# A change to a kernel

A Trainium2 kernel in raw Bass. Each change is traced through the code before it is run; then its result is given, and at the end why.

## The inputs

From the reference program:

~~~python
D_MODEL = 1024
BATCH = 1
SEQ = 256
DEPTH = 1
HEAD_DIM = 64
NSA_HEADS = 8
NSA_GROUPS = 2
NSA_HPG = NSA_HEADS // NSA_GROUPS
CMP_LEN = 32
CMP_STRIDE = 16
CMP_HIDDEN = 256
SEL_BLOCK = 64
SEL_TOPN = 16
WINDOW = 512
SB_HEADS = 8
Q_BLOCK = 128
ROPE_THETA = 10000.0
PEER_HEADS = 8
PEER_NKEYS = 128
PEER_N_EXPERTS = PEER_NKEYS * PEER_NKEYS
PEER_QDIM = 256
PEER_TOPK = 16
PEER_CHUNK = 128
EPS = 1e-6
NEG = -1e30
NSA_W = NSA_HEADS * HEAD_DIM
KV_W = NSA_GROUPS * HEAD_DIM
SB_W = SB_HEADS * HEAD_DIM
IN_WIDTH = NSA_W + 6 * KV_W + 3 * NSA_HEADS + 3 * SB_W + 2 * D_MODEL
kernel_name = "hybrid_nsa_stickbreaking_peer_block"
_drawn_inputs = setup_inputs
def setup_inputs(seed: int = 0) -> dict:
    key = jax.random.key(seed)
    ks = jax.random.split(key, 20)
    f = jnp.float32
    nrm = lambda k, shape, sc: jax.random.normal(k, shape, f) * sc
    L = DEPTH
    return {
        "x": nrm(ks[0], (BATCH, SEQ, D_MODEL), 1.0),
        "norm1_g": 1.0 + nrm(ks[1], (L, D_MODEL), 0.02),
        "w_in": nrm(ks[2], (L, D_MODEL, IN_WIDTH), D_MODEL ** -0.5),
        "q_norm_g": 1.0 + nrm(ks[3], (L, HEAD_DIM), 0.02),
        "k_norm_g": 1.0 + nrm(ks[4], (L, 3, HEAD_DIM), 0.02),
        "cmp_pos_k": nrm(ks[5], (L, CMP_LEN, HEAD_DIM), 0.1),
        "cmp_pos_v": nrm(ks[6], (L, CMP_LEN, HEAD_DIM), 0.1),
        "cmp_k_w1": nrm(ks[7], (L, CMP_LEN * HEAD_DIM, CMP_HIDDEN), (CMP_LEN * HEAD_DIM) ** -0.5),
        "cmp_k_w2": nrm(ks[8], (L, CMP_HIDDEN, HEAD_DIM), CMP_HIDDEN ** -0.5),
        "cmp_v_w1": nrm(ks[9], (L, CMP_LEN * HEAD_DIM, CMP_HIDDEN), (CMP_LEN * HEAD_DIM) ** -0.5),
        "cmp_v_w2": nrm(ks[10], (L, CMP_HIDDEN, HEAD_DIM), CMP_HIDDEN ** -0.5),
        "w_branch_nsa": nrm(ks[11], (L, NSA_W, D_MODEL), NSA_W ** -0.5),
        "w_branch_sb": nrm(ks[12], (L, SB_W, D_MODEL), SB_W ** -0.5),
        "w_out": nrm(ks[13], (L, D_MODEL, D_MODEL), D_MODEL ** -0.5),
        "norm2_g": 1.0 + nrm(ks[14], (L, D_MODEL), 0.02),
        "peer_w_query": nrm(ks[15], (L, D_MODEL, PEER_HEADS * PEER_QDIM), D_MODEL ** -0.5),
        "peer_subkeys": nrm(ks[16], (L, 2, PEER_NKEYS, PEER_QDIM // 2), (PEER_QDIM // 2) ** -0.5),
        "peer_u": nrm(ks[17], (L, PEER_N_EXPERTS, D_MODEL), D_MODEL ** -0.5),
        "peer_v": nrm(ks[18], (L, PEER_N_EXPERTS, D_MODEL), 0.5),
    }
def setup_inputs(seed=0):
    import zlib
    import numpy as np
    out = dict(_drawn_inputs(seed))
    spreads = {}
    factors = {'q_norm_g': 4.612, 'k_norm_g': 5.526, 'cmp_pos_k': 2.995}
    for name, (base, spread) in spreads.items():
        noise = np.random.default_rng([zlib.crc32(name.encode()), seed]).standard_normal(out[name].shape)
        drawn = base * np.exp(spread * noise) if base else spread * noise
        out[name] = __import__('jax').numpy.asarray(drawn.astype(out[name].dtype))
    for name, factor in factors.items():
        out[name] = (out[name] * factor).astype(out[name].dtype)
    return out
~~~

## The kernel

This version passes the check below. Parts that the changes do not touch are left out, as marked.

~~~python
from contextlib import ExitStack
import numpy as np
import concourse.bass as bass
from concourse import mybir
F32 = mybir.dt.float32
F32R = mybir.dt.float32r
U32 = mybir.dt.uint32
ALU = mybir.AluOpType
ACT = mybir.ActivationFunctionType
AXX = mybir.AxisListType.X
P = 128
D = 1024
T = 256
TB = T // P
KT = D // P
HD = 64
NH = 8
NG = 2
NC_ = (T - 32) // 16 + 1
CL = 32
CH = 256
TOPK = 16
NK = 128
NBLK = 128
EPS = 1e-6
NEG = -1e30
SCALE = 0.125
T_KC, T_VC = 0, 1
T_KV, T_Q = (2, 3, 4, 5), (10, 11, 12, 13)
T_W1 = (6, 7, 8, 9, 14, 15, 16, 17)
T_QSB, T_KSB = 18, 22
T_VSB = 26
T_GATE = 30
T_BR = 46
T_WQ = 62
N_PRE = 78
N_ALL = N_PRE + 2 * NBLK
RING = 4
SPLIT = 3
UNROLL = 12
WARM = 3
ROUTER = 62
NGRP = T // 4
HALF = NBLK // 2
EARLY = 7
TILES_KEYS, TILES_PAIRS = 14, 25
TILES_NUMBERS = ROUTER - 2 - TILES_KEYS - TILES_PAIRS
PARAMS = dict(g2=8, qg=64, kgc=64, kgs=128, posk=16, posv=16, w2k=128, w2v=128, subk=256, gw=192)
CONSTS = dict(cos=128, sin=128, cosc=64, sinc=64, tri=128, ones=128, mask=384 + 2 * NC_, msb=384, hasc=1, fold=32)
KEPT = dict(ident=128, iota=128, iota16=16, g1=8)
def offsets(table):
    out, at = {}, 0
    for k, n in table.items():
        out[k] = (at, n)
        at += n
    return out, at
PAR, NPAR = offsets(PARAMS)
CST, NCST = offsets(CONSTS)
KEP, NKEP = offsets(KEPT)
def build(nc, x_d, wpre_d, u_d, v_d, par_d, cst_d, kep_d, out_d):
    with ExitStack() as ctx:
        def sb(name, shape, dt=F32):
            return ctx.enter_context(nc.sbuf_tensor(name, shape, dt))
        def sem(name):
            return ctx.enter_context(nc.semaphore(name))
        bank = [ctx.enter_context(nc.psum_tensor(f"bank{i}", [P, 512], F32)) for i in range(8)]
        u_bank = (bank[5], bank[3], bank[4])
        q_bank = [(bank[a], bank[b]) for a, b in ((1, 2), (4, 5), (1, 2), (4, 5), (1, 2), (0, 3), (4, 5), (1, 2))]
        big = sb("big", [P, NBLK * T])
# ... lines 70 to 74 left out
        auxh = sb("auxh", [P, SPLIT * T], F32R)
        auxl = sb("auxl", [P, SPLIT * T], F32R)
        kep = sb("kep", [P, NKEP])
        eT = sb("eT", [P, 3, T])
        gw2 = sb("gw2", [P, T, 2], F32R)
        same = sb("same", [P, 2, 4, HALF])
        oneA = sb("oneA", [P, 2, 4, 2, HALF], F32R)
        gsum = sb("gsum", [P, HALF, 4])
        oneB = sb("oneB", [P, 2, 4, P], F32R)
        flatA, flatB = (oneA[:, :, :, :, :].rearrange("p q t r k -> p (q t r k)"),
                        oneB[:, :, :, :].rearrange("p q t k -> p (q t k)"))
        flatG = gw2[:, :, :].rearrange("p t r -> p (t r)")
        ohi = [flat[:, z * T:(z + 1) * T] for flat, n in ((flatB, 4), (auxh, 3), (flatG, 1)) for z in range(n)]
        olo = [flat[:, z * T:(z + 1) * T] for flat, n in ((flatA, 4), (auxl, 3)) for z in range(n)] + [flatG[:, T:2 * T]]
        out_parts = ((0, 4, flatB, flatA), (4, 3, auxh[:, :], auxl[:, :]), (7, 1, flatG[:, 0:T], flatG[:, T:2 * T]))
        mixh, mixl = xhi[:, 0:2, :], xlo[:, 0:2, :]
# ... lines 91 to 96 left out
        at = [0]
        def carve(n, start=None):
            if start is not None:
                at[0] = start
            a = at[0]
            at[0] += n
            assert at[0] <= NBLK * T
            return big[:, a:a + n]
# ... lines 105 to 107 left out
        def pv(k):
            a, n = PAR[k]
            return par[:, a:a + n]
        def cv_(k):
            a, n = CST[k]
            return cst[:, a:a + n]
        ident = kep[:, KEP["ident"][0]:KEP["ident"][0] + P]
        iota = kep[:, KEP["iota"][0]:KEP["iota"][0] + P]
        iota16 = kep[:, KEP["iota16"][0]:KEP["iota16"][0] + 16]
        g1 = kep[:, KEP["g1"][0]:KEP["g1"][0] + 8]
        xs = carve(TB * D).rearrange("p (b d) -> p b d", b=TB)
        st = carve(64)
        eps = carve(1)
        gcq, gsq = (carve(128).rearrange("p (b d) -> p b d", b=2) for _ in range(2))
        gck, gsk = (carve(256).rearrange("p (b s d) -> p b s d", b=2, s=2) for _ in range(2))
        gcc, gsc = carve(64), carve(64)
        nrm_at = at[0]
# ... lines 125 to 164 left out
        caf, cbf = carve(256), carve(256)
        i1f, i2f = carve(256), carve(256)
        gwt = carve(256)
        stg2 = [carve(256) for _ in range(2)]
        stg = [carve(256) for _ in range(4)]
        eqt = [[carve(256) for _ in range(2)] for _ in range(2)]
        key_at = tki.bitcast(U32)
        pair_row, pair_col = caf.bitcast(U32), cbf.bitcast(U32)
        smx = carve(32)
        rs2 = carve(2)
        assert at[0] <= NBLK * T
        loaded = [sem(f"tile_loaded{i}") for i in range(RING)]
        par_in = sem("par_in")
        cst_in = sem("cst_in")
        x0_in = [sem(f"x0_in{f}") for f in range(2)]
        x1_in = [sem(f"x1_in{f}") for f in range(2)]
        w1_in = [sem(f"w1_in{z}") for z in range(8)]
        kep_in = sem("kep_in")
        hi_done = sem("hi_done")
        lo_done = sem("lo_done")
        tile_used = sem("tile_used")
        dve_step = sem("dve_step")
        act_step = sem("act_step")
        N = {}
        def S(name):
            if name not in N:
                N[name] = sem(name)
            return N[name]
        def is_split(n):
            return n not in T_W1
        def splits(n):
            return n - sum(w < n for w in T_W1)
        def slot(n):
            return splits(n) % SPLIT
# ... lines 199 to 203 left out
        def branch_tile(i):
            return T_BR + max(2 * i - 1, 0)
        def out_tile(i):
            return T_BR + min(2 * i + 2, 15)
# ... lines 208 to 210 left out
        def each_tile(eng, count, body):
            steps = count // UNROLL
            if steps > 1:
                with eng.Fori(0, steps) as i:
                    for j in range(UNROLL):
                        body(i, j)
                for j in range(count - steps * UNROLL):
                    body(steps, j)
            else:
                for j in range(count):
                    body(0, j)
        block = ctx.enter_context(nc.Block())
        @block.sync
        def _(sp):
            for f in range(2):
                c = slice(f * 512, (f + 1) * 512)
                sp.dma_start(h[:, 0, c], x_d[0:P, c]).then_inc(x0_in[f], 16)
            for f in range(2):
                c = slice(f * 512, (f + 1) * 512)
                sp.dma_start(h[:, 1, c], x_d[P:2 * P, c]).then_inc(x1_in[f], 16)
            def load(slot, src):
                sp.dma_start(raw[:, slot, :], src).then_inc(loaded[slot], 16)
            load(0, wpre_d[0])
            load(1, wpre_d[1])
            sp.dma_start(par, par_d).then_inc(par_in, 16)
            load(2, wpre_d[2])
            sp.dma_start(cst, cst_d).then_inc(cst_in, 16)
            load(3, wpre_d[3])
            w1_between = {5: (0, 1), 10: (2,), 11: (3,), 12: (4, 5), 13: (6, 7)}
            for n in range(RING, T_QSB + RING):
                if is_split(n):
                    sp.wait_ge(lo_done, splits(n) - RING + 1)
                    load(splits(n) % RING, wpre_d[n])
                for z in w1_between.get(n, ()):
                    sp.dma_start(w1[:, z, :], wpre_d[T_W1[z]]).then_inc(w1_in[z], 16)
            def stream(src, first, at_, count):
                def one(i, j):
                    sp.wait_ge(lo_done, i * UNROLL + splits(first + at_ + j - RING + 1))
                    load(splits(first + at_ + j) % RING,
                         src[bass.ds(i * UNROLL + (at_ + j), 1)].rearrange("a p c -> (a p) c"))
                each_tile(sp, count, one)
            begin = T_QSB + RING
            stream(wpre_d, 0, begin, T_WQ + 8 - begin)
            sp.wait_ge(S("h_sum"), 2 * TB)
            for b in range(TB):
                sp.dma_start(out_d[b * P:(b + 1) * P, :], h[:, b, :]).then_inc(S("h_saved"), 16)
            stream(wpre_d, 0, T_WQ + 8, N_PRE - T_WQ - 8)
            stream(u_d, N_PRE, 0, NBLK)
            stream(v_d, N_PRE + NBLK, 0, HALF)
            sp.wait_ge(S("h_saved"), 16 * TB)
            sp.wait_ge(tile_used, N_PRE + NBLK + T // 32)
            for b in range(TB):
                sp.dma_start(h[:, b, :], out_d[b * P:(b + 1) * P, :]).then_inc(S("h_back"), 16)
            stream(v_d, N_PRE + NBLK, HALF, HALF)
            for z, (b, c, w) in enumerate(out_parts_v):
                sp.wait_ge(S("out_ready"), z + 1)
                sp.dma_start(out_d[b * P:(b + 1) * P, c:c + w], h[:, b, c:c + w]).then_inc(S("stored"), 16)
            sp.wait_ge(S("stored"), 16 * len(out_parts_v))
        @block.tensor
        def _(pe):
            def need(n):
                pe.wait_ge(hi_done, splits(n + 1))
                pe.wait_ge(lo_done, splits(n + 1))
            def tposed(n, out):
                need(n)
                s = slot(n)
                for k in range(KT):
# ... lines 278 to 281 left out
                    m = pe.matmul(out, wl, xh, start=False, stop=(k == KT - 1))
                m.then_inc(tile_used, 1)
            def two_tiles_x_high_first(n, out, low_out, m, out_m, low_out_m, x_ready, both_m=None):
                need(n)
                xx = [(xhi[:, k, :], xlo[:, k, :]) if n < T_WQ else (xqh[k], xql[k]) for k in range(KT)]
# ... lines 287 to 420 left out
            def qksb_tile(j):
                tposed(T_QSB + j, bank[(0, 3)[j // 2 % 2]][:, j % 2 * T:(j % 2 + 1) * T])
# ... lines 423 to 526 left out
            def log_sums(p):
                pe.wait_ge(S("l_masked"), p + 1)
                for i in range(2):
                    L = stick_l[:, i, :]
# ... lines 531 to 659 left out
            def u_tile(i, j, base):
                n, pair = N_PRE + base + j, (base + j) // 2
                if (base + j) % 2 == 0:
                    pe.wait_ge(S("bank45_read"), i * (UNROLL // 2) + (pair + NH - 2))
                loop_need(i, n)
                s = slot(n)
                out = u_bank[pair % 3][:, ((base + j) % 2) * T:((base + j) % 2 + 1) * T]
                for k in range(KT):
                    wh, wl = hi[:, s, k * P:(k + 1) * P], lo[:, s, k * P:(k + 1) * P]
                    pe.matmul(out, wh, xhi[:, k, :], start=(k == 0), stop=False)
                    pe.matmul(out, wh, xlo[:, k, :], start=False, stop=False)
                    m = pe.matmul(out, wl, xhi[:, k, :], start=False, stop=(k == KT - 1))
                m.then_inc(tile_used, 1)
            def g_group(i, j, base):
                g = base + j
                pe.wait_ge(S("oneA_ready"), i * UNROLL + (g + 1))
                pe.wait_ge(S("oneB_ready"), i * UNROLL + (g + 1))
                pe.wait_ge(S("bank67_read"), i * UNROLL + (g + 1))
                for t in range(4):
                    m = pe.matmul(bank[6 + g % 2][:, 2 * t * HALF:2 * (t + 1) * HALF], oneB[:, g % 2, t, :],
                                  oneA[:, g % 2, t, :, :], start=True, stop=True)
                m.then_inc(S("g_ready"), 1)
            pe.wait_ge(S("bank45_read"), NH - 1)
            pe.wait_ge(S("xn_lo"), KT)
            u_tile(0, 0, 0)
# ... lines 685 to 687 left out
            for w, src in enumerate((i1f, i2f)):
                for b in range(TB):
                    m = pe.transpose(bank[6][:, w * T + b * P:w * T + (b + 1) * P], src[:, b * P:(b + 1) * P], ident)
            m.then_inc(S("keysT"), 1)
            pe.wait_ge(S("router"), 1)
            for b in range(TB):
                m = pe.transpose(bank[7][:, b * P:(b + 1) * P], gwt[:, b * P:(b + 1) * P], ident)
            m.then_inc(S("routerT"), 1)
            for j in range(ROUTER, HALF):
                u_tile(0, j, 0)
            def g_and_u(i, j):
                g_group(i, j, 0)
                u_tile(i, j, HALF)
            each_tile(pe, NGRP, g_and_u)
            g_group(0, 0, NGRP)
            def v_tile(i, j, base, first=False, parts=None):
                n = V0 + base + j
                s, z = slot(n), n % SPLIT
                loop_need(i, n)
                if parts is None:
                    pe.wait_ge(S("wlo_done"), i * UNROLL + (base + j + 1))
                for b in range(TB):
                    if parts is not None:
                        pe.wait_ge(S("wlo_done" if b else "wlo_tokens"), base + j + 1 if b else parts)
                    c0 = z * T + b * P
                    wh, wl = auxh[:, c0:c0 + P], auxl[:, c0:c0 + P]
                    three = ((wh, hi), (wh, lo), (wl, hi))
                    for st_, (a_, w_) in enumerate(three):
                        for f in range(2):
                            m = pe.matmul(bank[2 * b + f][:, :], a_, w_[:, s, f * 512:(f + 1) * 512],
                                          start=(first and st_ == 0), stop=False, skip_group_check=True)
                m.then_inc(tile_used, 1)
            def last_two():
                for b, c, w in out_parts_v:
                    for j in (NBLK - 2, NBLK - 1):
                        n = V0 + j
                        s, z = slot(n), n % SPLIT
                        if (b, c) == (0, 0):
                            loop_need(0, n)
                            pe.wait_ge(S("wlo_done"), j + 1)
                        c0 = z * T + b * P
                        wh, wl = auxh[:, c0:c0 + P], auxl[:, c0:c0 + P]
                        for st_, (a_, w_) in enumerate(((wh, hi), (wh, lo), (wl, hi))):
                            m = pe.matmul(bank[2 * b + c // 512][:, c % 512:c % 512 + w], a_, w_[:, s, c:c + w],
                                          start=False, stop=(j == NBLK - 1 and st_ == 2), skip_group_check=True)
                    m.then_inc(S("sum_ready"), 1)
            def g_and_v(i, j):
                g_group(i, j, NGRP + 1)
                v_tile(i, j, 1)
            v_tile(0, 0, 0, first=True, parts=1)
            each_tile(pe, NGRP - 1, g_and_v)
            v_tile(0, 0, HALF, parts=2)
            each_tile(pe, HALF - 3, lambda i, j: v_tile(i, j, HALF + 1))
            last_two()
        @block.scalar
        def _(act):
            own = [0]
            def link(ins):
                own[0] += 1
                ins.then_inc(act_step, 1)
                act.wait_ge(act_step, own[0])
            def split_hi(n):
                act.wait_ge(loaded[splits(n) % RING], 16 * (splits(n) // RING + 1))
                if n >= SPLIT:
                    act.wait_ge(tile_used, slot_user(n) + 1)
                act.activation(hi[:, slot(n), :], raw[:, splits(n) % RING, :], ACT.Copy).then_inc(hi_done, 1)
            def squares(b):
                act.activation(xs[:, b, :], h[:, b, :], ACT.Square, accum_out=st[:, b:b + 1]).then_inc(S("sq"), 1)
# ... lines 756 to 759 left out
            def x_hi(k, which):
                act.wait_ge(S("xT_ready"), (which * KT + k) // 2 + 1)
                act.activation(xhi[:, k, :] if which == 0 else xqh[k], bank[4 + k // 2][:, (k % 2) * T:(k % 2 + 1) * T],
                               ACT.Copy, scale=(g1 if which == 0 else pv("g2"))[:, k:k + 1]).then_inc(S("xhi_ready"), 1)
            def xn_hi(k):
                act.wait_ge(S("xn"), k + 1)
                act.activation(xhi[:, k, :], xn[:, k % 2, :], ACT.Copy).then_inc(S("xn_hi"), 1)
            LN_EXP, GELU = "natural_log_exp_and_others", "gelu_apprx_tanh_and_others"
# ... lines 768 to 978 left out
            def loop_hi(i, n):
                act.wait_ge(loaded[splits(n) % RING], i * (16 * (UNROLL // RING)) + 16 * (splits(n) // RING + 1))
                act.wait_ge(tile_used, i * UNROLL + (n - SPLIT + 1))
                act.activation(hi[:, slot(n), :], raw[:, splits(n) % RING, :], ACT.Copy).then_inc(hi_done, 1)
            def gelu_pair(i, j, base):
                if (base + j) % 2:
                    act.wait_ge(tile_used, i * UNROLL + (N_PRE + base + j + 1))
                    act.activation(big[:, bass.ds(i * (UNROLL * T) + (base + j - 1) * T, 2 * T)],
                                   u_bank[(base + j) // 2 % 3][:, :], ACT.Gelu_apprx_tanh).then_inc(S("bank45_read"), 1)
            def squares_b(i, j, base):
                g = base + j
                if g >= 2:
                    act.wait_ge(S("g_ready"), i * UNROLL + (g - 1))
                for t in range(4):
                    i2 = eT[:, 1, bass.ds(i * (4 * UNROLL) + (4 * (g % NGRP) + t), 1)]
                    m = act.activation(oneB[:, g % 2, t, :], iota, ACT.Square, bias=i2, scale=-1.0)
                m.then_inc(S("dist_sq"), 1)
            def relu_b(i, j, base):
                g = base + j
                act.wait_ge(S("dist_sq"), i * UNROLL + (g + 1))
                act.activation(oneB[:, g % 2, :, :], oneB[:, g % 2, :, :].bitcast(F32), ACT.Relu, bias=1.0,
                               scale=-1.0).then_inc(S("oneB_ready"), 1)
            def w_hi(i, b):
                s = (V0 + b) % SPLIT
                act.activation(auxh[:, s * T:(s + 1) * T], big[:, bass.ds(i * (UNROLL * T) + b * T, T)],
                               ACT.Copy).then_inc(S("whi_done"), 1)
            def w_hi_tokens(b, tb, done):
                c0 = (V0 + b) % SPLIT * T + tb * P
                act.activation(auxh[:, c0:c0 + P], big[:, b * T + tb * P:b * T + (tb + 1) * P],
                               ACT.Copy).then_inc(S(done), 1)
# ... lines 1009 to 1011 left out
            def u_step_g(i, j):
                squares_b(i, j, 2)
                loop_hi(i, N_PRE + HALF + j + SPLIT)
                relu_b(i, j, 2)
                gelu_pair(i, j, HALF)
# ... lines 1017 to 1034 left out
                relu_b(0, j - ROUTER, 0)
                gelu_pair(0, j, 0)
            each_tile(act, HALF - 2, u_step_g)
            act.wait_ge(S("weighed"), 1 + NGRP // 2)
            w_hi_tokens(0, 0, "whi_tokens")
            loop_hi(0, N_PRE + 2 * HALF - 2 + SPLIT)
            squares_b(0, 0, NGRP)
            relu_b(0, 0, NGRP)
            act.wait_ge(S("weighed"), 1 + NGRP)
            w_hi_tokens(0, 1, "whi_done")
            for b in range(1, SPLIT - 1):
                w_hi(0, b)
            squares_b(0, 1, NGRP)
            relu_b(0, 1, NGRP)
            gelu_pair(0, HALF - 1, HALF)
            loop_hi(0, N_PRE + NBLK - 1 + SPLIT)
            def v_step_g(i, j):
                squares_b(i, j, NGRP + 2)
                w_hi(i, j + SPLIT - 1)
                relu_b(i, j, NGRP + 2)
                loop_hi(i, V0 + j + SPLIT)
            def v_step(i, j):
                loop_hi(i, V0 + HALF + j + SPLIT)
                w_hi(i, HALF + j + SPLIT)
            each_tile(act, HALF - SPLIT, v_step_g)
            squares_b(0, HALF - 1, NGRP)
            w_hi(0, HALF - 1)
            relu_b(0, HALF - 1, NGRP)
            loop_hi(0, V0 + HALF)
            loop_hi(0, V0 + HALF + 1)
            act.wait_ge(S("weighed"), 1 + NGRP + NGRP // 2)
            w_hi_tokens(HALF, 0, "whi_tokens")
            act.wait_ge(S("weighed"), 1 + 2 * NGRP)
            w_hi_tokens(HALF, 1, "whi_done")
            w_hi(0, HALF + 1)
            loop_hi(0, V0 + HALF + 2)
            w_hi(0, HALF + 2)
            each_tile(act, HALF - SPLIT, v_step)
        @block.vector
        def _(dve):
            own = [0]
            def link(ins):
                own[0] += 1
                ins.then_inc(dve_step, 1)
                dve.wait_ge(dve_step, own[0])
            def split_lo(n):
                dve.wait_ge(hi_done, splits(n + 1))
                dve.tensor_tensor(lo[:, slot(n), :], raw[:, splits(n) % RING, :], hi[:, slot(n), :].bitcast(F32),
                                  ALU.subtract).then_inc(lo_done, 1)
            def sharpen(v, y, t):
                link(dve.tensor_tensor(t, y, y, ALU.mult))
# ... lines 1086 to 1088 left out
            def var(ssq, v, y, n):
                link(dve.tensor_scalar(v, ssq, 1.0 / n, EPS, ALU.mult, ALU.add))
                dve.tensor_copy(y, v).then_inc(S("var"), 1)
            def norm_block(b):
                v, y, t = (st[:, c + b:c + b + 1] for c in (2, 8, 4))
                first, second = (st[:, 6 + 10 * b + f:7 + 10 * b + f] for f in range(2))
                dve.wait_ge(S("sq_half"), 2 * b + 1)
                dve.tensor_scalar(st[:, 12 + b:13 + b], first, 1.0 / D, EPS, ALU.mult, ALU.add).then_inc(S("part"), 1)
                dve.wait_ge(S("sq_half"), 2 * b + 2)
                dve.wait_ge(S("part"), b + 1)
# ... lines 1099 to 1181 left out
            def heads(ap_, nh):
                return ap_.rearrange("p (a d) -> p a d", a=nh)
            def per_slot(tab, p_, rep):
                return tab.unsqueeze(2).broadcast_to([p_, tab.shape[1], rep, HD])
# ... lines 1186 to 1236 left out
                       [heads(qrot[:, b, :], 8)], S("qrot") if b else None)
                if b == 0:
                    split_lo(21)
            dve.wait_ge(S("qrot"), 1)
            for n in range(22, 25):
                split_lo(n)
            dve.wait_ge(S("sqk"), 3)
            link(dve.tensor_reduce(st[0:NC_, 26:28], heads(nrm_c[0:NC_, :], 2), AXX, ALU.add))
            var(st[0:NC_, 26:28], st[0:NC_, 26:28], st[0:NC_, 24:26], HD)
            dve.wait_ge(S("rs"), 3)
            sharpen(st[0:NC_, 26:28], st[0:NC_, 24:26], st[0:NC_, 28:30])
            n, a_, b_ = (heads(z[0:NC_, 0:P], 2) for z in (nrm_n, nrm_q, nrm_b))
            kd = kcd[0:NC_, :].rearrange("p (g c) -> p g c", g=2)
# ... lines 1250 to 1389 left out
            def loop_lo(i, n):
                dve.wait_ge(hi_done, i * UNROLL + splits(n + 1))
                dve.tensor_tensor(lo[:, slot(n), :], raw[:, splits(n) % RING, :], hi[:, slot(n), :].bitcast(F32),
                                  ALU.subtract).then_inc(lo_done, 1)
# ... lines 1394 to 1450 left out
            def sum_picked(c):
                dve.wait_ge(S("picked"), 2 * (c + 1))
                for side, dst in enumerate((i1f, i2f)):
                    dve.tensor_reduce(dst[:, c * 16:c * 16 + 16], eq[c % 2][side], AXX, ALU.add).then_inc(S("key_numbers"), 1)
            for c in range(16):
                if c >= 2:
# ... lines 1457 to 1466 left out
            cv3 = cval.rearrange("p (c k) -> p c k", k=16)
            g3 = gwt.rearrange("p (c k) -> p c k", k=16)
            dve.tensor_tensor(g3, cv3, cv3[:, :, 0:1].broadcast_to([P, 16, 16]), ALU.subtract).then_inc(S("router_d"), 1)
            dve.wait_ge(S("router_exp"), 1)
            link(dve.tensor_reduce(smx[:, 0:16], g3, AXX, ALU.add))
            link(dve.reciprocal(smx[:, 16:32], smx[:, 0:16]))
            dve.tensor_tensor(g3, g3, smx[:, 16:32].unsqueeze(2).broadcast_to([P, 16, 16]), ALU.mult).then_inc(S("router"), 1)
            dve.wait_ge(S("keysT"), 1)
            dve.tensor_copy(eT[:, 0:2, :], bank[6][:, :].rearrange("p (w t) -> p w t", w=2)).then_inc(S("bank67_read"), 1)
            dve.wait_ge(S("bank67_read"), 1)
            by_block = big[:, :].rearrange("p (e t) -> p e t", t=T)
            def keys_equal(i, j, base):
                g = base + j
                e0 = 0 if g < NGRP else HALF
                if g >= 2:
                    dve.wait_ge(S("oneA_ready"), i * UNROLL + (g - 1))
                i1 = eT[:, 0, bass.ds(i * (4 * UNROLL) + 4 * (g % NGRP), 4)].unsqueeze(2).broadcast_to([P, 4, HALF])
                dve.tensor_tensor(same[:, g % 2, :, :], iota[:, e0:e0 + HALF].unsqueeze(1).broadcast_to([P, 4, HALF]),
                                  i1, ALU.is_equal).then_inc(S("same"), 1)
            def rows_a(i, j, base):
                g = base + j
                dve.wait_ge(S("same"), i * UNROLL + (g + 1))
                eq_ = same[:, g % 2, :, :].unsqueeze(2).broadcast_to([P, 4, 2, HALF])
                w_ = gw2[:, bass.ds(i * (4 * UNROLL) + 4 * (g % NGRP), 4), :].bitcast(F32)
                dve.tensor_tensor(oneA[:, g % 2, :, :, :], eq_, w_.unsqueeze(3).broadcast_to([P, 4, 2, HALF]),
                                  ALU.mult).then_inc(S("oneA_ready"), 1)
            def add_parts(i, j, base):
                g = base + j
                dve.wait_ge(S("g_ready"), i * UNROLL + (g + 1))
                dve.wait_ge(S("weighed"), i * UNROLL + (g + 1))
                parts = bank[6 + g % 2][:, :].rearrange("p (t r e) -> p e t r", t=4, r=2)
                dve.tensor_reduce(gsum[:, :, :], parts, AXX, ALU.add).then_inc(S("bank67_read"), 1)
            def weigh(i, j, base):
                g = base + j
                e0 = 0 if g < NGRP else HALF
                dve.wait_ge(S("bank67_read"), i * UNROLL + (g + 3))
                w4 = by_block[:, e0:e0 + HALF, bass.ds(i * (4 * UNROLL) + 4 * (g % NGRP), 4)]
                dve.tensor_tensor(w4, gsum[:, :, :], w4, ALU.mult).then_inc(S("weighed"), 1)
# ... lines 1505 to 1516 left out
            for j in range(ROUTER + 1, HALF):
                loop_lo(0, N_PRE + j + SPLIT)
            dve.wait_ge(S("bank45_read"), NH + HALF // 2)
            dve.tensor_copy(gsum[:, 0, 0:1], eT[:, 2, 0:1]).then_inc(S("weighed"), 1)
            def group_step(i, j, base, keys=True, rows=True):
                add_parts(i, j, base)
                if keys:
                    keys_equal(i, j, base + 3)
                weigh(i, j, base)
                if rows:
                    rows_a(i, j, base + 2)
            def u_step_g(i, j):
                group_step(i, j, 0)
                loop_lo(i, N_PRE + HALF + j + SPLIT)
            each_tile(dve, NGRP - 4, u_step_g)
            for j in range(NGRP - 4, NGRP - 1):
                u_step_g(0, j)
            group_step(0, NGRP - 1, 0)
            V0 = N_PRE + NBLK
            add_parts(0, 0, NGRP)
            keys_equal(0, 0, NGRP + 3)
            dve.wait_ge(S("bank45_read"), NH + NBLK // 2)
            weigh(0, 0, NGRP)
            rows_a(0, 0, NGRP + 2)
            loop_lo(0, N_PRE + NBLK - 1 + SPLIT)
            def v_step_g(i, j):
                group_step(i, j, NGRP + 1)
                loop_lo(i, V0 + j + SPLIT)
            each_tile(dve, NGRP - 4, v_step_g)
            for j in range(NGRP - 4, NGRP - 1):
                group_step(0, j, NGRP + 1, keys=False, rows=j == NGRP - 4)
                loop_lo(0, V0 + j + SPLIT)
            loop_lo(0, V0 + NGRP - 1 + SPLIT)
            each_tile(dve, HALF - SPLIT, lambda i, j: loop_lo(i, V0 + HALF + j + SPLIT))
            dve.wait_ge(S("h_back"), 16 * TB)
            for z, (b, c, w) in enumerate(out_parts_v):
                dve.wait_ge(S("sum_ready"), z + 1)
                dve.tensor_tensor(h[:, b, c:c + w], h[:, b, c:c + w], bank[2 * b + c // 512][:, c % 512:c % 512 + w],
                                  ALU.add).then_inc(S("out_ready"), 1)
        @block.gpsimd
        def _(pool):
            msb = cv_("msb").unsqueeze(1).broadcast_to([P, 2, 384])
            for p in range(4):
                if p:
                    pool.wait_ge(S("z_read"), p + 1)
                    pool.wait_ge(S("after"), p)
                    pool.tensor_tensor(stick_l, stick_x, msb, ALU.mult).then_inc(S("l_masked"), 1)
                pool.wait_ge(S("x_exp"), p + 1)
                if p:
                    pool.wait_ge(S("osb"), p)
                pool.tensor_tensor(stick_a, stick_x, msb, ALU.mult).then_inc(S("a_ready"), 1)
            def xn_lo(k):
                pool.wait_ge(S("xn_hi"), k + 1)
                pool.tensor_tensor(xlo[:, k, :], xn[:, k % 2, :], xhi[:, k, :].bitcast(F32),
                                   ALU.subtract).then_inc(S("xn_lo"), 1)
            pool.wait_ge(S("rB"), 1)
            for k in range(KT):
                if k >= 2:
                    pool.wait_ge(S("xn_lo"), k - 1)
                pool.tensor_tensor(xn[:, k % 2, :], xqh[k].bitcast(F32), xql[k].bitcast(F32), ALU.add).then_inc(S("xn_sum"), 1)
                if k:
                    xn_lo(k - 1)
                pool.wait_ge(S("xn_sum"), k + 1)
                pool.tensor_tensor(xn[:, k % 2, :], xn[:, k % 2, :], rB, ALU.mult).then_inc(S("xn"), 1)
            xn_lo(KT - 1)
            pool.wait_ge(S("keys_chosen"), 1)
            for c in range(16):
                if c >= 4:
                    pool.wait_ge(S("pairs_chosen"), c - 3)
                s1 = tkv[:, c * 32:c * 32 + 16].unsqueeze(2).broadcast_to([P, 16, 16])
                s2 = tkv[:, c * 32 + 16:c * 32 + 32].unsqueeze(1).broadcast_to([P, 16, 16])
                pool.tensor_tensor(stg[c % 4].rearrange("p (a b) -> p a b", a=16), s1, s2,
                                   ALU.add).then_inc(S("pair_sums"), 1)
            for c in range(16):
                for side in range(2):
                    pool.wait_ge(S("placed"), 2 * c + side + 1)
                    e3 = eqt[c % 2][side].rearrange("p (k a) -> p k a", k=16)
                    at_ = c * 32 + 16 * side
                    pool.tensor_tensor(e3, e3, tki[:, at_:at_ + 16].unsqueeze(1).broadcast_to([P, 16, 16]),
                                       ALU.mult).then_inc(S("picked"), 1)
            V0 = N_PRE + NBLK
            def w_lo(i, b):
                s = (V0 + b) % SPLIT
                pool.wait_ge(S("whi_done"), i * UNROLL + (b + 1))
                pool.tensor_tensor(auxl[:, s * T:(s + 1) * T], big[:, bass.ds(i * (UNROLL * T) + b * T, T)],
                                   auxh[:, s * T:(s + 1) * T].bitcast(F32), ALU.subtract).then_inc(S("wlo_done"), 1)
            def w_lo_tokens(b, tb, ready, count, done):
                pool.wait_ge(S(ready), count)
                c0 = (V0 + b) % SPLIT * T + tb * P
                pool.tensor_tensor(auxl[:, c0:c0 + P], big[:, b * T + tb * P:b * T + (tb + 1) * P],
                                   auxh[:, c0:c0 + P].bitcast(F32), ALU.subtract).then_inc(S(done), 1)
            def w_lo_behind_rows(i, j):
                pool.wait_ge(S("oneA_ready"), i * UNROLL + (NGRP + SPLIT + j + 1))
                w_lo(i, SPLIT + j)
            w_lo_tokens(0, 0, "whi_tokens", 1, "wlo_tokens")
            w_lo_tokens(0, 1, "whi_done", 1, "wlo_done")
            for b in range(1, SPLIT):
                w_lo(0, b)
            each_tile(pool, HALF - SPLIT, w_lo_behind_rows)
            w_lo_tokens(HALF, 0, "whi_tokens", 2, "wlo_tokens")
            w_lo_tokens(HALF, 1, "whi_done", HALF + 1, "wlo_done")
            each_tile(pool, HALF - 1, lambda i, j: w_lo(i, HALF + 1 + j))
    return nc
def lay_out(a):
    f = np.float32
    win = a["w_in"][0]
    col = {}
    at = 0
# ... lines 1625 to 1629 left out
    def stationary(w):
        return w.reshape(KT, P, -1, P).transpose(2, 1, 0, 3).reshape(-1, P, 1024)
    def moving(w):
        return w.reshape(4, 2, P, 512).transpose(0, 2, 1, 3).reshape(4, P, 1024)
    def compress(w):
        return w.reshape(4, 4, P, CH).transpose(0, 2, 1, 3).reshape(4, P, 1024)
# ... lines 1636 to 1653 left out
    def put(name, x):
        at, n = PAR[name]
        par[:, at:at + n] = x
# ... lines 1657 to 1667 left out
def constants():
    f = np.float32
    cst, kep = np.zeros((P, NCST), f), np.zeros((P, NKEP), f)
    def put(name, x):
        at, n = CST[name]
        cst[:, at:at + n] = x
# ... lines 1674 to 1693 left out
    put("msb", np.concatenate([strict, np.ones((P, P)), strict], 1))
    put("hasc", np.where(r >= CL - 1, 1.0, 0.0))
    put("fold", np.where(r % 32 == np.arange(32)[None], 1.0, 0.0))
    kep[:, KEP["ident"][0]:KEP["ident"][0] + P] = np.eye(P)
    kep[:, KEP["iota"][0]:KEP["iota"][0] + P] = k
    kep[:, KEP["iota16"][0]:KEP["iota16"][0] + 16] = np.arange(16)[None]
    return cst, kep
def kernel(**inputs):
    import concourse.bacc as bacc
    from concourse.bass_utils import run_bass_kernel_spmd
    a = {k: np.asarray(v) for k, v in inputs.items()}
    wpre, u, v, par = lay_out(a)
    cst, kep = constants()
    kep[:, KEP["g1"][0]:KEP["g1"][0] + 8] = a["norm1_g"][0].reshape(KT, P).T
    arrays = dict(x_d=np.ascontiguousarray(a["x"][0]), wpre_d=wpre, u_d=u, v_d=v, par_d=par, cst_d=cst, kep_d=kep)
    nc = bacc.Bacc("TRN2", target_bir_lowering=False, num_devices=1)
    args = [nc.dram_tensor(k, x.shape, mybir.dt.from_np(x.dtype), kind="ExternalInput").ap() for k, x in arrays.items()]
    args.append(nc.dram_tensor("out_d", (T, D), F32, kind="ExternalOutput").ap())
    build(nc, *args)
    r = run_bass_kernel_spmd(nc, [arrays], core_ids=[0])
    return r.results[0]["out_d"].reshape(1, T, D)
~~~

## The check

Each version is built for the chip and then run in the instruction-level simulator with its race detector on. The run must end, and the outputs must be finite and agree with the reference within bounds. A version can fail by a data race, a semaphore race, a deadlock, NaN or inf, wrong values, a read of memory that it has not written, or a refusal by the build. The simulator fills memory that was never written with NaN and refuses most reads of bytes that still belong to an earlier tile.

## Change 1, to the kernel above

~~~diff
--- before.py
+++ after.py
@@ -42,12 +42,13 @@
 ROUTER = 62
 NGRP = T // 4
 HALF = NBLK // 2
+GRING = 4
 EARLY = 7
 TILES_KEYS, TILES_PAIRS = 14, 25
 TILES_NUMBERS = ROUTER - 2 - TILES_KEYS - TILES_PAIRS
 PARAMS = dict(g2=8, qg=64, kgc=64, kgs=128, posk=16, posv=16, w2k=128, w2v=128, subk=256, gw=192)
 CONSTS = dict(cos=128, sin=128, cosc=64, sinc=64, tri=128, ones=128, mask=384 + 2 * NC_, msb=384, hasc=1, fold=32)
-KEPT = dict(ident=128, iota=128, iota16=16, g1=8)
+KEPT = dict(ident=128, iota=128, iota16=16, g1=8, tok=2)
 def offsets(table):
     out, at = {}, 0
     for k, n in table.items():
@@ -81,6 +82,12 @@
         oneA = sb("oneA", [P, 2, 4, 2, HALF], F32R)
         gsum = sb("gsum", [P, HALF, 4])
         oneB = sb("oneB", [P, 2, 4, P], F32R)
+        chosen_w = sb("chosen_w", [P, 2 * P])
+        chosen_at = sb("chosen_at", [P, 2 * P], U32)
+        gring = sb("gring", [P, GRING, T])
+        gate_d = nc.dram_tensor("gate_d", (NBLK * P * T, 1), F32, kind="Internal").ap()
+        gate_tiles = gate_d.rearrange("(e p t) o -> e p (t o)", e=NBLK, p=P)
+        gate_fours = gate_d.rearrange("(z e p t) o -> z p e (t o)", z=NBLK // 4, e=4, p=P)
         flatA, flatB = (oneA[:, :, :, :, :].rearrange("p q t r k -> p (q t r k)"),
                         oneB[:, :, :, :].rearrange("p q t k -> p (q t k)"))
         flatG = gw2[:, :, :].rearrange("p t r -> p (t r)")
@@ -115,6 +122,7 @@
         iota = kep[:, KEP["iota"][0]:KEP["iota"][0] + P]
         iota16 = kep[:, KEP["iota16"][0]:KEP["iota16"][0] + 16]
         g1 = kep[:, KEP["g1"][0]:KEP["g1"][0] + 8]
+        tok_at = kep[:, KEP["tok"][0]:KEP["tok"][0] + 2]
         xs = carve(TB * D).rearrange("p (b d) -> p b d", b=TB)
         st = carve(64)
         eps = carve(1)
@@ -172,7 +180,8 @@
         pair_row, pair_col = caf.bitcast(U32), cbf.bitcast(U32)
         smx = carve(32)
         rs2 = carve(2)
-        assert at[0] <= NBLK * T
+        assert at[0] <= (NBLK - 1) * T
+        nought = carve(T, start=(NBLK - 1) * T)
         loaded = [sem(f"tile_loaded{i}") for i in range(RING)]
         par_in = sem("par_in")
         cst_in = sem("cst_in")
@@ -180,6 +189,8 @@
         x1_in = [sem(f"x1_in{f}") for f in range(2)]
         w1_in = [sem(f"w1_in{z}") for z in range(8)]
         kep_in = sem("kep_in")
+        gate_in = [sem(f"gate_in{z}") for z in range(GRING)]
+        scattered = [sem(f"scattered{b}") for b in range(TB)]
         hi_done = sem("hi_done")
         lo_done = sem("lo_done")
         tile_used = sem("tile_used")
@@ -261,7 +272,21 @@
             sp.wait_ge(tile_used, N_PRE + NBLK + T // 32)
             for b in range(TB):
                 sp.dma_start(h[:, b, :], out_d[b * P:(b + 1) * P, :]).then_inc(S("h_back"), 16)
-            stream(v_d, N_PRE + NBLK, HALF, HALF)
+            for b in range(TB):
+                sp.wait_ge(scattered[b], 16 * 16 * NH)
+            def v_and_gates(i, j):
+                sp.wait_ge(lo_done, i * UNROLL + splits(N_PRE + NBLK + HALF + j - RING + 1))
+                load(splits(N_PRE + NBLK + HALF + j) % RING,
+                     v_d[bass.ds(i * UNROLL + (HALF + j), 1)].rearrange("a p c -> (a p) c"))
+                sp.wait_ge(S("gated"), i * UNROLL + (j + 1))
+                sp.dma_start(gring[:, j % GRING, :], gate_tiles[bass.ds(i * UNROLL + (HALF + GRING + j), 1)].rearrange(
+                    "a p t -> (a p) t")).then_inc(gate_in[j % GRING], 16)
+            for m in range(GRING):
+                sp.dma_start(gring[:, m, :], gate_tiles[HALF + m]).then_inc(gate_in[m], 16)
+            each_tile(sp, HALF - GRING, v_and_gates)
+            for m in range(HALF - GRING, HALF):
+                sp.wait_ge(lo_done, splits(N_PRE + NBLK + HALF + m - RING + 1))
+                load(splits(N_PRE + NBLK + HALF + m) % RING, v_d[HALF + m])
             for z, (b, c, w) in enumerate(out_parts_v):
                 sp.wait_ge(S("out_ready"), z + 1)
                 sp.dma_start(out_d[b * P:(b + 1) * P, c:c + w], h[:, b, c:c + w]).then_inc(S("stored"), 16)
@@ -691,7 +716,7 @@
             m.then_inc(S("keysT"), 1)
             pe.wait_ge(S("router"), 1)
             for b in range(TB):
-                m = pe.transpose(bank[7][:, b * P:(b + 1) * P], gwt[:, b * P:(b + 1) * P], ident)
+                m = pe.transpose(bank[7][:, b * P:(b + 1) * P], chosen_w[:, b * P:(b + 1) * P], ident)
             m.then_inc(S("routerT"), 1)
             for j in range(ROUTER, HALF):
                 u_tile(0, j, 0)
@@ -699,7 +724,6 @@
                 g_group(i, j, 0)
                 u_tile(i, j, HALF)
             each_tile(pe, NGRP, g_and_u)
-            g_group(0, 0, NGRP)
             def v_tile(i, j, base, first=False, parts=None):
                 n = V0 + base + j
                 s, z = slot(n), n % SPLIT
@@ -731,13 +755,8 @@
                             m = pe.matmul(bank[2 * b + c // 512][:, c % 512:c % 512 + w], a_, w_[:, s, c:c + w],
                                           start=False, stop=(j == NBLK - 1 and st_ == 2), skip_group_check=True)
                     m.then_inc(S("sum_ready"), 1)
-            def g_and_v(i, j):
-                g_group(i, j, NGRP + 1)
-                v_tile(i, j, 1)
             v_tile(0, 0, 0, first=True, parts=1)
-            each_tile(pe, NGRP - 1, g_and_v)
-            v_tile(0, 0, HALF, parts=2)
-            each_tile(pe, HALF - 3, lambda i, j: v_tile(i, j, HALF + 1))
+            each_tile(pe, NBLK - 3, lambda i, j: v_tile(i, j, 1))
             last_two()
         @block.scalar
         def _(act):
@@ -1038,38 +1057,30 @@
             act.wait_ge(S("weighed"), 1 + NGRP // 2)
             w_hi_tokens(0, 0, "whi_tokens")
             loop_hi(0, N_PRE + 2 * HALF - 2 + SPLIT)
-            squares_b(0, 0, NGRP)
-            relu_b(0, 0, NGRP)
             act.wait_ge(S("weighed"), 1 + NGRP)
             w_hi_tokens(0, 1, "whi_done")
             for b in range(1, SPLIT - 1):
                 w_hi(0, b)
-            squares_b(0, 1, NGRP)
-            relu_b(0, 1, NGRP)
             gelu_pair(0, HALF - 1, HALF)
             loop_hi(0, N_PRE + NBLK - 1 + SPLIT)
-            def v_step_g(i, j):
-                squares_b(i, j, NGRP + 2)
+            def v_step_weighed(i, j):
                 w_hi(i, j + SPLIT - 1)
-                relu_b(i, j, NGRP + 2)
                 loop_hi(i, V0 + j + SPLIT)
-            def v_step(i, j):
+            def w_hi_gated(i, m):
+                act.wait_ge(S("gated"), i * UNROLL + (m + 1))
+                w_hi(i, HALF + m)
+            def v_step_gated(i, j):
                 loop_hi(i, V0 + HALF + j + SPLIT)
-                w_hi(i, HALF + j + SPLIT)
-            each_tile(act, HALF - SPLIT, v_step_g)
-            squares_b(0, HALF - 1, NGRP)
+                w_hi_gated(i, j + SPLIT)
+            each_tile(act, HALF - SPLIT, v_step_weighed)
             w_hi(0, HALF - 1)
-            relu_b(0, HALF - 1, NGRP)
             loop_hi(0, V0 + HALF)
             loop_hi(0, V0 + HALF + 1)
-            act.wait_ge(S("weighed"), 1 + NGRP + NGRP // 2)
-            w_hi_tokens(HALF, 0, "whi_tokens")
-            act.wait_ge(S("weighed"), 1 + 2 * NGRP)
-            w_hi_tokens(HALF, 1, "whi_done")
-            w_hi(0, HALF + 1)
+            w_hi_gated(0, 0)
+            w_hi_gated(0, 1)
             loop_hi(0, V0 + HALF + 2)
-            w_hi(0, HALF + 2)
-            each_tile(act, HALF - SPLIT, v_step)
+            w_hi_gated(0, 2)
+            each_tile(act, HALF - SPLIT, v_step_gated)
         @block.vector
         def _(dve):
             own = [0]
@@ -1240,6 +1251,8 @@
             dve.wait_ge(S("qrot"), 1)
             for n in range(22, 25):
                 split_lo(n)
+            dve.wait_ge(tile_used, T_W1[7] + 1)
+            dve.memset(nought, 0.0).then_inc(S("nought"), 1)
             dve.wait_ge(S("sqk"), 3)
             link(dve.tensor_reduce(st[0:NC_, 26:28], heads(nrm_c[0:NC_, :], 2), AXX, ALU.add))
             var(st[0:NC_, 26:28], st[0:NC_, 26:28], st[0:NC_, 24:26], HD)
@@ -1470,7 +1483,13 @@
             dve.wait_ge(S("router_exp"), 1)
             link(dve.tensor_reduce(smx[:, 0:16], g3, AXX, ALU.add))
             link(dve.reciprocal(smx[:, 16:32], smx[:, 0:16]))
-            dve.tensor_tensor(g3, g3, smx[:, 16:32].unsqueeze(2).broadcast_to([P, 16, 16]), ALU.mult).then_inc(S("router"), 1)
+            dve.tensor_tensor(chosen_w[:, :].rearrange("p (c k) -> p c k", k=16), g3,
+                              smx[:, 16:32].unsqueeze(2).broadcast_to([P, 16, 16]), ALU.mult).then_inc(S("router"), 1)
+            link(dve.scalar_tensor_tensor(caf, i1f, 128.0, i2f, ALU.mult, ALU.add))
+            for b in range(TB):
+                m = dve.tensor_scalar(chosen_at[:, b * P:(b + 1) * P], caf[:, b * P:(b + 1) * P], float(T),
+                                      tok_at[:, b:b + 1], ALU.mult, ALU.add)
+            m.then_inc(S("chosen"), 1)
             dve.wait_ge(S("keysT"), 1)
             dve.tensor_copy(eT[:, 0:2, :], bank[6][:, :].rearrange("p (w t) -> p w t", w=2)).then_inc(S("bank67_read"), 1)
             dve.wait_ge(S("bank67_read"), 1)
@@ -1530,24 +1549,51 @@
                 loop_lo(i, N_PRE + HALF + j + SPLIT)
             each_tile(dve, NGRP - 4, u_step_g)
             for j in range(NGRP - 4, NGRP - 1):
-                u_step_g(0, j)
-            group_step(0, NGRP - 1, 0)
+                group_step(0, j, 0, keys=j + 3 < NGRP, rows=j + 2 < NGRP)
+                loop_lo(0, N_PRE + HALF + j + SPLIT)
+            group_step(0, NGRP - 1, 0, keys=False, rows=False)
             V0 = N_PRE + NBLK
-            add_parts(0, 0, NGRP)
-            keys_equal(0, 0, NGRP + 3)
+            def w_lo(i, b):
+                s = (V0 + b) % SPLIT
+                dve.wait_ge(S("whi_done"), i * UNROLL + (b + 1))
+                dve.tensor_tensor(auxl[:, s * T:(s + 1) * T], big[:, bass.ds(i * (UNROLL * T) + b * T, T)],
+                                  auxh[:, s * T:(s + 1) * T].bitcast(F32), ALU.subtract).then_inc(S("wlo_done"), 1)
+            def w_lo_tokens(b, tb, ready, count, done):
+                dve.wait_ge(S(ready), count)
+                c0 = (V0 + b) % SPLIT * T + tb * P
+                dve.tensor_tensor(auxl[:, c0:c0 + P], big[:, b * T + tb * P:b * T + (tb + 1) * P],
+                                  auxh[:, c0:c0 + P].bitcast(F32), ALU.subtract).then_inc(S(done), 1)
+            def gate_block(i, m):
+                dve.wait_ge(gate_in[m % GRING], i * (16 * (UNROLL // GRING)) + 16 * (m // GRING + 1))
+                of_block = big[:, bass.ds(i * (UNROLL * T) + (HALF + m) * T, T)]
+                dve.tensor_tensor(of_block, of_block, gring[:, m % GRING, :], ALU.mult).then_inc(S("gated"), 1)
+            w_lo_tokens(0, 0, "whi_tokens", 1, "wlo_tokens")
+            w_lo_tokens(0, 1, "whi_done", 1, "wlo_done")
+            loop_lo(0, N_PRE + NBLK - 1 + SPLIT)
+            w_lo(0, 1)
+            def v_step_weighed(i, j):
+                w_lo(i, j + SPLIT - 1)
+                loop_lo(i, V0 + j + SPLIT)
+            each_tile(dve, HALF - SPLIT, v_step_weighed)
             dve.wait_ge(S("bank45_read"), NH + NBLK // 2)
-            weigh(0, 0, NGRP)
-            rows_a(0, 0, NGRP + 2)
-            loop_lo(0, N_PRE + NBLK - 1 + SPLIT)
-            def v_step_g(i, j):
-                group_step(i, j, NGRP + 1)
-                loop_lo(i, V0 + j + SPLIT)
-            each_tile(dve, NGRP - 4, v_step_g)
-            for j in range(NGRP - 4, NGRP - 1):
-                group_step(0, j, NGRP + 1, keys=False, rows=j == NGRP - 4)
-                loop_lo(0, V0 + j + SPLIT)
-            loop_lo(0, V0 + NGRP - 1 + SPLIT)
-            each_tile(dve, HALF - SPLIT, lambda i, j: loop_lo(i, V0 + HALF + j + SPLIT))
+            gate_block(0, 0)
+            gate_block(0, 1)
+            w_lo(0, HALF - 1)
+            loop_lo(0, V0 + HALF)
+            loop_lo(0, V0 + HALF + 1)
+            gate_block(0, 2)
+            gate_block(0, 3)
+            w_lo(0, HALF)
+            w_lo(0, HALF + 1)
+            loop_lo(0, V0 + HALF + 2)
+            w_lo(0, HALF + 2)
+            def v_step_gated(i, j):
+                loop_lo(i, V0 + HALF + j + SPLIT)
+                gate_block(i, j + GRING)
+                w_lo(i, HALF + j + SPLIT)
+            each_tile(dve, HALF - GRING, v_step_gated)
+            loop_lo(0, V0 + NBLK - 1)
+            w_lo(0, NBLK - 1)
             dve.wait_ge(S("h_back"), 16 * TB)
             for z, (b, c, w) in enumerate(out_parts_v):
                 dve.wait_ge(S("sum_ready"), z + 1)
@@ -1555,6 +1601,12 @@
                                   ALU.add).then_inc(S("out_ready"), 1)
         @block.gpsimd
         def _(pool):
+            def clear(z):
+                pool.dma_start(gate_fours[HALF // 4 + z], nought.unsqueeze(1).broadcast_to([P, 4, T])).then_inc(S("cleared"), 16)
+            pool.wait_ge(S("nought"), 1)
+            for z in range(4):
+                pool.wait_ge(lo_done, splits(T_KSB + 2 * z))
+                clear(z)
             msb = cv_("msb").unsqueeze(1).broadcast_to([P, 2, 384])
             for p in range(4):
                 if p:
@@ -1565,6 +1617,8 @@
                 if p:
                     pool.wait_ge(S("osb"), p)
                 pool.tensor_tensor(stick_a, stick_x, msb, ALU.mult).then_inc(S("a_ready"), 1)
+                for z in range(3):
+                    clear(4 + 3 * p + z)
             def xn_lo(k):
                 pool.wait_ge(S("xn_hi"), k + 1)
                 pool.tensor_tensor(xlo[:, k, :], xn[:, k % 2, :], xhi[:, k, :].bitcast(F32),
@@ -1594,28 +1648,17 @@
                     at_ = c * 32 + 16 * side
                     pool.tensor_tensor(e3, e3, tki[:, at_:at_ + 16].unsqueeze(1).broadcast_to([P, 16, 16]),
                                        ALU.mult).then_inc(S("picked"), 1)
-            V0 = N_PRE + NBLK
-            def w_lo(i, b):
-                s = (V0 + b) % SPLIT
-                pool.wait_ge(S("whi_done"), i * UNROLL + (b + 1))
-                pool.tensor_tensor(auxl[:, s * T:(s + 1) * T], big[:, bass.ds(i * (UNROLL * T) + b * T, T)],
-                                   auxh[:, s * T:(s + 1) * T].bitcast(F32), ALU.subtract).then_inc(S("wlo_done"), 1)
-            def w_lo_tokens(b, tb, ready, count, done):
-                pool.wait_ge(S(ready), count)
-                c0 = (V0 + b) % SPLIT * T + tb * P
-                pool.tensor_tensor(auxl[:, c0:c0 + P], big[:, b * T + tb * P:b * T + (tb + 1) * P],
-                                   auxh[:, c0:c0 + P].bitcast(F32), ALU.subtract).then_inc(S(done), 1)
-            def w_lo_behind_rows(i, j):
-                pool.wait_ge(S("oneA_ready"), i * UNROLL + (NGRP + SPLIT + j + 1))
-                w_lo(i, SPLIT + j)
-            w_lo_tokens(0, 0, "whi_tokens", 1, "wlo_tokens")
-            w_lo_tokens(0, 1, "whi_done", 1, "wlo_done")
-            for b in range(1, SPLIT):
-                w_lo(0, b)
-            each_tile(pool, HALF - SPLIT, w_lo_behind_rows)
-            w_lo_tokens(HALF, 0, "whi_tokens", 2, "wlo_tokens")
-            w_lo_tokens(HALF, 1, "whi_done", HALF + 1, "wlo_done")
-            each_tile(pool, HALF - 1, lambda i, j: w_lo(i, HALF + 1 + j))
+            pool.wait_ge(S("chosen"), 1)
+            pool.wait_ge(S("router"), 1)
+            pool.wait_ge(S("cleared"), 16 * (HALF // 4))
+            for h_ in range(NH):
+                for b in range(TB):
+                    if h_:
+                        pool.wait_ge(scattered[b], 16 * 16 * h_)
+                    for k in range(16):
+                        c = (b * NH + h_) * 16 + k
+                        pool.indirect_dma_start(gate_d, bass.IndirectOffsetOnAxis(chosen_at[:, c:c + 1], 0),
+                                                chosen_w[:, c:c + 1], None, compute_op=ALU.add).then_inc(scattered[b], 16)
     return nc
 def lay_out(a):
     f = np.float32
@@ -1697,6 +1740,7 @@
     kep[:, KEP["ident"][0]:KEP["ident"][0] + P] = np.eye(P)
     kep[:, KEP["iota"][0]:KEP["iota"][0] + P] = k
     kep[:, KEP["iota16"][0]:KEP["iota16"][0] + 16] = np.arange(16)[None]
+    kep[:, KEP["tok"][0]:KEP["tok"][0] + 2] = r + P * np.arange(2)[None]
     return cst, kep
 def kernel(**inputs):
     import concourse.bacc as bacc
@@ -1706,7 +1750,7 @@
     cst, kep = constants()
     kep[:, KEP["g1"][0]:KEP["g1"][0] + 8] = a["norm1_g"][0].reshape(KT, P).T
     arrays = dict(x_d=np.ascontiguousarray(a["x"][0]), wpre_d=wpre, u_d=u, v_d=v, par_d=par, cst_d=cst, kep_d=kep)
-    nc = bacc.Bacc("TRN2", target_bir_lowering=False, num_devices=1)
+    nc = bacc.Bacc("TRN2", target_bir_lowering=False, num_devices=1, dynamic_dma_scratch_size=8192)
     args = [nc.dram_tensor(k, x.shape, mybir.dt.from_np(x.dtype), kind="ExternalInput").ap() for k, x in arrays.items()]
     args.append(nc.dram_tensor("out_d", (T, D), F32, kind="ExternalOutput").ap())
     build(nc, *args)
~~~

### Trace

1. The hunks, in order.
- Constants: `GRING = 4`; `kep` gains `tok=2`.
- Buffers: `chosen_w`, `chosen_at`, `gring`; DRAM `gate_d` with views `gate_tiles` and `gate_fours`; `tok_at`.
- `nought` is `big` columns 127*256 to 32767, block 127.
- Semaphores `gate_in[4]` and `scattered[2]`; also `nought`, `cleared`, `chosen`, `gated`.
- sync: waits for the scatters, then interleaves v tiles 64..127 with gate tiles into `gring`.
- tensor: transposes `chosen_w`; groups 64..127 go; v tiles run alone.
- scalar: squares and relu of the second half go; `w_hi_gated` is added.
- vector: memset of `nought`, `chosen_w`, `chosen_at`, the `w_lo` family, `gate_block`.
- gpsimd: 16 clears and 256 accumulating scatters; its `w_lo` work goes.
- Host: `tok` data, DMA scratch 8192.

2. Space. `chosen_w` and `chosen_at` take 1024 bytes each per partition, `gring` 4*256*4 = 4096, `tok` 8: 6152 in all. The Trainium skill's SBUF page gives a 16 KiB DMA scratch, and the argument asks for 8192, so 8192 bytes are released. Growth is below what is released. The ring's sufficiency for these scatters is not settled by printed lines.

3. Scatter address. `caf = 128*i1f + i2f`, then times 256 plus the token. The largest is 16383*256+255 = 4194303, below 2^24, so fp32 is exact. `gate_tiles` is e, p, t; the old path compares block number with `eT[:, 0]` (i1) and the partition with `eT[:, 1]` (i2). The layouts agree. `tok` supplies p and 128+p.

4. Writers of the new operands. `chosen_w` is written by the multiply with `router`; the PE transposes and the scatter both wait on `router`. `caf` is linked before `chosen_at` reads it. The second `chosen_at` write carries `chosen`, with the first ahead of it on the in-order engine. Both operands lie outside `big`, so gelu cannot overwrite them.

5. Do the accumulates collide? One DMA holds 128 different tokens. The 16 k values of a head are distinct expert pairs for a token. The next head waits `scattered[b] >= 256*h_`, which is 16 DMAs times 16. The two `b` values have disjoint tokens. The skill's warning on repeated indices and accumulates in flight is met.

6. Clears. z = 0..3, then 4+3p+z for p = 0..3, gives 4..15; all 16 are issued, covering blocks 64..127. `cleared >= 256` is their full count and precedes the scatters. Blocks 0..63 are never cleared, and scatters with i1 < 64 accumulate into unwritten DRAM. No `gate_tiles` load reads those blocks, so values reaching the output are unaffected; whether the simulator objects to the read inside the accumulate is an open risk.

7. `nought` at its start. The memset waits `tile_used >= 18`, and Pool waits `nought >= 1` before reading. Which carved name held these columns earlier lies in left-out lines. The first read sees zeros.

8. `nought` at its end: who next writes block 127, and does that writer wait for the clears' reads? `gelu_pair(0, HALF - 1, HALF)` has base+j = 127. It writes columns from 126*256, length 512, so it overwrites block 127 entirely. Its wait is `tile_used >= N_PRE + 128`.
The clear DMAs read `nought` and signal only `cleared`. Its sole waiter is Pool, just before the scatters. Pool's later signals are `scattered[b]`, waited on by sync only after `h_back`, before v tiles 64 onwards.
ACT issues this gelu before `loop_hi(0, V0 + 2)`. PE u tile 127 depends on tile splits, `bank45_read`, and group signals. DVE's group chain depends on `keysT`, `routerT` and its own work; Pool's contribution there ends at `picked`. The `picked` increments follow the issue of all clears but, by the printed waits, not their completion. The skill's DMA page says that only the full completion increment shows that a DMA is done. No path therefore runs from a clear's completion to the gelu write through the printed waits: by them, SBUF read and write of block 127 are unordered.

9. Could an old wait cover it? The removed Pool `w_lo` work came after `picked` too, and DVE now does it without consulting Pool. In time, the clears are likely finished long before u tile 127, but that is duration, not a wait.

10. First-half groups. In the tail j=60 prepares keys 63 and rows 62; j=61 only rows 63; j=62 and 63 nothing. ACT's 62 iterations at base 2 end at group 63, and PE runs 64 groups. The counts match, with `weighed` ending at 65, as ACT waits.

11. v weights, first half. ACT `w_hi(j+2)` follows the previous `loop_hi`, which waited for tile j-1, the former user of that slot. DVE's `w_lo` waits `whi_done`, and therefore the same PE release. The last looped trip is body(5,0), `w_hi` of 62; then 63 follows `loop_hi(V0+63)`, which waited for tile 60. PE waits `wlo_done >= j+2` for tile j+1.

12. Bank 3. Tile 0 writes banks 0 to 3, and u pair 61 used bank 3. Its gelu precedes `whi_tokens` on ACT, which precedes `wlo_tokens`, which PE awaits. This is ordered.

13. Gate ring. Sync primes slots 0..3; at trip j it waits `gated >= j+1`, then refills slot j%4 with block 68+j. Trip 0 loads 68, trip 30 (i=2, j=6) loads 98 into slot 2, trip 59 loads 127. DVE waits 48i+16*(m//4+1); for m = 4, 32; for m = 63 it is i=4, j+4=15, 192+64 = 256, the sixteenth load of slot 3. Each slot has its own semaphore.

14. A cycle among sync, ACT and DVE? DVE gates 0 and 1, splits 64 and 65, gates 2 and 3, then splits 66. Sync trip 2 needs `gated` 2 from trip 1, already done, to load 66. Trip 3 needs `gated` 3 and the split of 64, then loads 67. ACT `w_hi` 67 needs `gated` 4, given before DVE reaches `loop_lo` 67. At the end sync loads 124..127 as splits 121..124 finish; `gated` reaches 64, `wlo_done` 128, and `last_two` has its counts. No cycle appears.

15. Gates multiply blocks 64..127 only after `bank45_read >= NH + 64`, so all gelu writes precede. `gate_d` is read only after both `scattered` totals, 2048 each.

16. Weighing. The strongest finding is step 8: no printed wait orders the clear DMAs' reads of `nought` before gelu writes block 127, on every schedule, though a detector that sees only overlap in time could miss it. Next is the accumulate onto uncleared blocks 0..63, whose results are not consumed. The remaining arithmetic and ring counts hold. The forecast is a data race on `nought`, with a real chance that the check does not register it.

Verdict before the run: it fails with a data race (chance of passing: 42 in 100).

### Result

The version failed with a data race.

~~~text
RaceCondition: Single-core race (core 0)
WRITE(big) without proper synchronization with prior op READ(big) that updates cleared to 256, but this WRITE only waited on cleared >= 240. The prior op is SDMA packets on SWDGE queue 0 (qPoolDynamic) engines 0,1,2,3,4,5,6,7,8,9,10,11,12,13,14,15 (#15 on engine 0).
Prior Instruction I-8221 :  PL DMACopy out=[dt.float32@gate_d_set+4063232:[[256, 128], [32768, 4], [1, 256]]] in=[dt.float32@big_set+32512:[[32768, 128], [0, 4], [1, 256]]] queue=qPoolDynamic mode=Copy oob_is_err=True cce_op=AluOpType.bypass single_packet=False ant_dge_precooked=False  update:S[cleared]+=16
Current Instruction I-5575 : ACT Activation wait:S[tile_used]>=206 out=[dt.float32@big_set+32256:[[32768, 128], [1, 512]]] in=[dt.float32@bank5_set:[[512, 128], [1, 512]], 0, 1, 0] func=ActivationFunctionType.Gelu_apprx_tanh  update:S[bank45_read]++1
~~~

## Trying a fix

Step 8 found it: I-8221 is the clear with z = 15 reading `nought`, raising `cleared` to 256; I-5575 is `gelu_pair(0, HALF - 1, HALF)`, waiting only on `tile_used` 206. ACT needs the full count before this write, the only printed one that overwrites `nought`.

~~~diff
--- before.py
+++ after.py
@@ -1062,4 +1062,5 @@
             for b in range(1, SPLIT - 1):
                 w_hi(0, b)
+            act.wait_ge(S("cleared"), 16 * (HALF // 4))
             gelu_pair(0, HALF - 1, HALF)
             loop_hi(0, N_PRE + NBLK - 1 + SPLIT)
~~~

All 16 clears add 16 each, so 256 proves that every read of `nought` has ended before ACT overwrites block 127. The clears wait on nothing that follows this gelu, so no cycle is added, and no space or increment changes. What remains is a fault the first one may hide: accumulates onto uncleared blocks 0 to 63, the smaller DMA scratch, or a count in the gated half. A pass is more likely than not. Chance of passing: 73 in 100.

The patched version passed the check.

The run confirms that ACT's wait for the full count closes the reported race, though the version was not run on a chip. It cures the fault; this gelu merely gives up running beside unfinished clears. The uncleared blocks 0..63 stay. One phrase is false: "the only printed one that overwrites `nought`". `gate_block` with m = 63 also overwrites it, but after this gelu, through `bank45_read`.

## Why change 1 failed

The deciding rule comes from the Trainium skill's DMA page: only the full completion increment shows that a DMA is done.

No printed line of the kernel before the change shows a DMA that reads this block; the place of `h`, which DMAs store, lies in left-out lines.

A chip has the same missing order: a late read would put gelu values in `gate_d` as starting gates. The long distance makes that unlikely (not run).

The trace in hindsight. The forecast was right. Step 8 decided it, naming the buffer, both accesses and the sole waiter.

Its "No path therefore runs from a clear's completion to the gelu write" agrees with the printed waits. The message reports only the sixteenth clear and credits 240, which no printed wait explains; 240 is fifteen clears of 16 each, so it counts the first fifteen as ordered before this write.

Step 14 is false in "Trip 3 needs `gated` 3 and the split of 64": its load of 67 needs tile 63 split. "As splits 121..124 finish" should be 120..123.

Step 5's distinct pairs rest on the left-out lines that choose keys and pairs; step 7 leaves the earlier owner of the columns open.

The result settles that the checker sees the race. The patched version still accumulates into uncleared blocks 0..63, so the simulator accepted that.

To carry over. When a change adds DMAs that read memory which an engine later overwrites, follow the full completion count to the engine that overwrites it; a wait on the issuing engine helps only if a later signal carries it there.
